# Delta-rule and convolution token mixer followed by a 32-expert top-4 MoE

A Trainium2 kernel in raw Bass, and a series of changes to it. Each change is traced through the code, then its result is given.

The kernel issues explicit instructions on five queues and orders them with semaphores. A token mixer runs first, with convolution and delta-rule heads over 16 meta tokens and 256 tokens; routing then picks four of 32 experts per token. Each expert runs one main block of 64 slots and, where it has more tokens, up to three overflow blocks under `If`: the tensor queue gathers, projects and scatters, while the scalar and vector queues empty PSUM and apply the gated activation. The sync queue refills two gate/up slots in `ring` and one down slot. The `MAIN` and `OVER` tables map each step of block `n` to a semaphore and a count, and `ovi` holds each expert's overflow count, first block index and last block index.

## The inputs

The reference program's inputs, by name, type and shape:

~~~text
x: float32 [1, 256, 1024]
meta_tokens: float32 [16, 1024]
norm_mix_g: float32 [1, 1024]
w_in: float32 [1, 1024, 3080]
conv_qkv_w: float32 [1, 4, 1536]
a_log: float32 [1, 4]
dt_bias: float32 [1, 4]
dn_norm_g: float32 [1, 128]
w_dn_out: float32 [1, 512, 1024]
b_glu: float32 [1, 1024]
conv_dw_w: float32 [1, 31, 512]
conv_dw_b: float32 [1, 512]
conv_ln_g: float32 [1, 512]
conv_ln_b: float32 [1, 512]
w_conv_out: float32 [1, 512, 1024]
b_conv_out: float32 [1, 1024]
w_merge: float32 [1, 1024, 2048]
b_merge: float32 [1, 2048]
w_out: float32 [1, 1024, 1024]
norm_ffn_g: float32 [1, 1024]
w_router: float32 [1, 1024, 32]
b_router: float32 [1, 32]
w_gate_up: float32 [1, 32, 1024, 2048]
b_gate_up: float32 [1, 32, 2048]
w_down: float32 [1, 32, 1024, 1024]
b_down: float32 [1, 32, 1024]
final_norm_g: float32 [1024]
~~~

## The kernel

This version passes the check below. Parts that the changes do not touch are left out, as marked.

~~~python
from contextlib import ExitStack
import numpy as np
import concourse.bass as bass
from concourse import mybir
F32 = mybir.dt.float32
I32 = mybir.dt.int32
ACT = mybir.ActivationFunctionType
ALU = mybir.AluOpType
AX = mybir.AxisListType.X
P = 128
D = 1024
KT = D // P
TOK = 256
NT = TOK // P
META = 16
SEQ = META + TOK
H = 4
HW_ = H * P
TAPS = 4
CT = 4
WIDE = 31
PAD = WIDE - 1 - META
E = 32
TOPK = 4
FT = 8
SLOTS = 64
BLOCKS = TOK // SLOTS
EPS = 1e-6
LN_EPS = 1e-5
UNITS = [(META, 0), (P, META), (P, META + P)]
C_TAP = 0
C_BGLU = C_TAP + TAPS * 3 * H
C_DWB = C_BGLU + 2 * CT
C_LNG = C_DWB + CT
C_LNB = C_LNG + CT
C_BCONV = C_LNB + CT
C_BMERGE = C_BCONV + KT
C_NMIX = C_BMERGE + 2 * KT
C_NFFN = C_NMIX + KT
C_DN = C_NFFN + KT
N_COLS = C_DN + 1
Q0, K0, V0 = 0, 4, 8
GB0, GA0, GO0, MG0 = 12, 16, 20, 24
N_PROJ = 40
PROJ_BANKS = 3
TABW = 2 * FT + 2 * NT
def build(nc, x, meta_tokens, norm_mix_g, w_in, conv_qkv_w, a_log, dt_bias, dn_norm_g, w_dn_out,
# ... lines 48 to 50 left out
    with ExitStack() as ctx:
        def sb(name, shape, dt=F32):
            return ctx.enter_context(nc.sbuf_tensor(name, shape, dt))
        def sem(name):
            return ctx.enter_context(nc.semaphore(name))
        GU = 2 * FT * P
# ... lines 57 to 63 left out
            def take(*shape):
                n = int(np.prod(shape))
                v = area[:, at[0]:at[0] + n]
                at[0] += n
                assert at[0] <= limit
                if len(shape) == 2:
                    return v.rearrange("p (a b) -> p a b", a=shape[0])
                if len(shape) == 3:
                    return v.rearrange("p (a b c) -> p a b c", a=shape[0], b=shape[1])
                return v
# ... lines 74 to 120 left out
        t2 = aT[:, 1, :, :].rearrange("p a b -> p (a b)")
        moeW = carve(0, 7808)
        hN = moeW(NT, D)
        gu_s = moeW(2 * FT * SLOTS)
        tS = moeW(FT, 2, SLOTS)
        sg = moeW(FT, SLOTS)
        hid = moeW(FT, SLOTS)
        xg = moeW(KT, SLOTS)
        y_s = moeW(512)
        hid_o = moeW(FT, SLOTS)
        og = moeW(NT, P)
        pT = moeW(2, TOK)
        oh = moeW(NT, SLOTS)
        hid_end = NT * D + 2 * FT * SLOTS + 2 * FT * SLOTS + 3 * FT * SLOTS
        bd = work[:, hid_end:hid_end + D]
        nov = sg[:, :, :].rearrange("p a b -> p (a b)")[0:E, 0:3 * P].rearrange("p (a c) -> p a c", a=3)
        gT = hid[:, :, :].rearrange("p a b -> p (a b)")[0:E, 0:TOK]
        tS_flat = tS[:, :, :, :].rearrange("p a b c -> p (a b c)")
        xg_o = tS_flat[:, 0:512].rearrange("p (k s) -> p k s", k=KT)
        y_o = gu_s[:, 0:512]
        pT_o = gu_s[:, 512:512 + TOK]
        acc = sb("acc", [P, NT, D])
        ident = sb("ident", [P, P])
        ones = sb("ones", [P, P])
        tri = sb("tri", [P, P])
        tris = sb("tris", [P, P])
        iota = sb("iota", [P, TOK])
        cols = sb("cols", [P, N_COLS])
        dwc = sb("dwc", [P, WIDE * CT])
        tab = sb("tab", [P, E, TABW])
        tabE = sb("tabE", [P, 2, TABW])
        ovi = sb("ovi", [P, 3, E], I32)
        ab = sb("ab", [P, 3, 2 * H])
        tok_s = sb("tok_s", [P, 12, 3, H])
# ... lines 155 to 159 left out
        msk = sb("msk", [P, NT, E])
        gat = sb("gat", [P, NT, E])
        top = sb("top", [P, NT, 8])
        topi = sb("topi", [P, NT, 8], mybir.dt.uint32)
# ... lines 164 to 166 left out
        psum = ctx.enter_context(nc.psum_tensor("psum", [P, 8, 512], F32))
        pb = [psum[:, i, :] for i in range(8)]
        def heads(b, n=P, parts=P):
            return pb[b][0:parts, 0:H * n].rearrange("p (h c) -> p h c", h=H)
        s_x, s_meta, s_rows, s_small, s_bd = sem("x_in"), sem("meta_in"), sem("rows_in"), sem("small_in"), sem("bd_in")
        s_bgu, s_wab, s_wr, s_gf = sem("bgu_in"), sem("wab_in"), sem("wr_in"), sem("gf_in")
        s_mixw = [sem("mixw_in0"), sem("mixw_in1")]
# ... lines 174 to 209 left out
        MAIN = dict(oh=(m_oh, 4, 0), ga=(m_ga, 1, 0), pt=(m_pt, 1, 0), xg=(m_xg, 1, 0), ptc=(m_ptc, 1, 0), gu=(m_gu, KT // 2, KT // 2 - 1),
# ... lines 211 to 213 left out
        PE_N, DVE_N, ACT_N = 7, 14, 4
        OVER = dict(ga=(o_pe, PE_N, 0), gu=(o_pe, PE_N, 1), t=(o_pe, PE_N, 2), pt=(o_pe, PE_N, 3), y=(o_pe, PE_N, 4),
                    sc=(o_pe, PE_N, 5), oh=(o_dve, DVE_N, 0), xg=(o_dve, DVE_N, 4), ev=(o_dve, DVE_N, 5), tb=(o_dve, DVE_N, 6),
                    g=(o_dve, DVE_N, 8), up=(o_dve, DVE_N, 9), a=(o_dve, DVE_N, 10), hid=(o_dve, DVE_N, 11),
                    add=(o_dve, DVE_N, 12), ea=(o_act, ACT_N, 0), ptc=(o_act, ACT_N, 1), sig=(o_act, ACT_N, 2), ye=(o_act, ACT_N, 3))
        def wait(eng, S, step, n, times=1):
            s, by_block, before = S[step]
            eng.wait_ge(s, n * by_block + (before + times))
        N_LVL = 7
        lvl_units = [[u for u in range(3) if (1 << l) < UNITS[u][0]] for l in range(N_LVL)]
        XB = {1: 3, 2: 5, 0: 7}
        YB = {1: 4, 2: 6, 0: 7}
        def small_at(u, what):
            n, _ = UNITS[u]
            b = {"x": XB, "y": YB, "yt": XB}[what][u]
            o = {"x": 0, "y": 64, "yt": 128}[what] if u == 0 else 0
            return pb[b][0:n, o:o + H * n].rearrange("p (h c) -> p h c", h=H)
# ... lines 231 to 243 left out
        N_MIX = 14
        def wait_mixw(eng, g):
            eng.wait_ge(s_mixw[g % 2], 16 * (g // 2 + 1))
        block = ctx.enter_context(nc.Block())
        @block.sync
        def _(sp):
            def load_gate_up(e, s, q):
                dst = ring[:, (s * KT + 2 * q) * GU:(s * KT + 2 * q + 2) * GU].rearrange("p (k n) -> p k n", k=2)
                src = w_gate_up[0][e].rearrange("(q k p) n -> q p k n", p=P, k=2)[q]
                sp.dma_start(dst, src).then_inc(s_gu[s][q], 16)
            def load_down(e):
                for q in range(4):
                    dst = ring[:, DN0 + 2 * q * D:DN0 + 2 * (q + 1) * D].rearrange("p (k n) -> p k n", k=2)
                    src = w_down[0][e].rearrange("(q k p) n -> q p k n", p=P, k=2)[q]
                    sp.dma_start(dst, src).then_inc(s_dn[q], 16)
# ... lines 259 to 268 left out
            sp.wait_ge(s_oa, 2)
            sp.dma_start(bd[0:E, :], b_down[0]).then_inc(s_bd, 16)
            for q in (0, 1):
                load_gate_up(0, 0, q)
# ... lines 273 to 279 left out
            load_gate_up(1, 1, 0)
            sp.wait_ge(s_wo, 4)
            load_gate_up(1, 1, 1)
            load_gate_up(1, 1, 2)
            load_down(0)
            sp.wait_ge(s_lg, NT)
            load_gate_up(1, 1, 3)
            def load_next(e, s):
                sp.wait_ge(m_gu, (KT // 2) * e + 1)
                sp.sem_inc(s_over, 1)
                more = sp.value_load(ovi[0:1, 0, bass.ds(e, 1)], min_val=0, max_val=BLOCKS - 1)
                with sp.If(more > 0):
                    last = sp.value_load(ovi[0:1, 2, bass.ds(e, 1)], min_val=0, max_val=E * BLOCKS)
                    wait(sp, OVER, "gu", last)
                    sp.sem_inc(s_over, 1)
                for q in range(KT // 2):
                    sp.wait_ge(m_gu, (KT // 2) * e + (q + 1))
                    sp.sem_inc(s_over, 1)
                    load_gate_up(e + 2, s, q)
                sp.wait_ge(m_y, e + 1)
                load_down(e + 1)
            sp.wait_ge(s_ovv, 2)
            with sp.Fori(0, E // 2 - 1) as i:
                for s in range(2):
                    load_next(2 * i + s, s)
            sp.wait_ge(m_y, E - 1)
            load_down(E - 1)
            sp.dma_start(gu_w[0][0][:, 0:D], final_norm_g.rearrange("(a d) -> a d", a=1).to_broadcast([P, D])).then_inc(s_gf, 16)
            for t in range(NT):
                sp.wait_ge(s_f4, t + 1)
                sp.dma_start(out[0][t * P:(t + 1) * P, :], acc[:, t, :]).then_inc(s_out, 16)
            sp.wait_ge(s_out, 16 * NT)
        @block.gpsimd
        def _(pool):
            steps = [0]
            def link(ins):
                steps[0] += 1
                ins.then_inc(s_pool, 1)
                pool.wait_ge(s_pool, steps[0])
# ... lines 319 to 321 left out
            pool.wait_ge(s_const, 3)
            link(pool.memset(ident[:, :], 0.0))
            pool.affine_select(out=ident[:, :], in_=ident[:, :], compare_op=ALU.not_equal, fill=1.0, base=0,
                               pattern=[[-1, P]], channel_multiplier=1).then_inc(s_const, 1)
            pool.affine_select(out=tri[:, :], in_=ones[:, :], compare_op=ALU.is_ge, fill=0.0, base=0,
                               pattern=[[1, P]], channel_multiplier=-1).then_inc(s_const, 1)
            pool.affine_select(out=tris[:, :], in_=ones[:, :], compare_op=ALU.is_gt, fill=0.0, base=0,
                               pattern=[[1, P]], channel_multiplier=-1).then_inc(s_const, 1)
            link(pool.memset(lvl[:, :, :], 0.0))
# ... lines 331 to 342 left out
        def _(sc):
            steps = [0]
            def step(ins):
                steps[0] += 1
                ins.then_inc(act, 1)
            def settle():
                sc.wait_ge(act, steps[0])
            def rows(dst, src):
                sc.dma_start(dst, src).then_inc(s_rows, 16)
# ... lines 352 to 466 left out
            for t in range(NT):
                sc.wait_ge(s_msk, t + 1)
                nc.scalar.activation(gat[:, t, :], lg[:, t, :], ACT.Exp, bias=st[:, 16 + t:17 + t]).then_inc(s_ex, 1)
            def gu_copy(S, n):
                wait(sc, S, "gu", n)
                nc.scalar.activation(gu_s[:, 0:512], pb[0][:, :], ACT.Copy).then_inc(S["ea"][0], 1)
            def pt_copy(S, n, dst):
                wait(sc, S, "pt", n)
                nc.scalar.activation(dst, pb[5][:, 0:TOK], ACT.Copy).then_inc(S["ptc"][0], 1)
            def sigmoid(S, n):
                wait(sc, S, "g", n)
                nc.scalar.activation(sg[:, :, :], tS[:, :, 0, :], ACT.Sigmoid, scale=1.702).then_inc(S["sig"][0], 1)
            def y_copy(S, n, dst):
                wait(sc, S, "y", n)
                nc.scalar.activation(dst, pb[5][:, :], ACT.Copy).then_inc(S["ye"][0], 1)
            def expert(e, j, first, last):
                gu_copy(MAIN, e)
                sigmoid(MAIN, e)
                if not last:
                    pt_copy(MAIN, e + 1, pT[:, 1 - j, :])
                more = sc.value_load(ovi[0:1, 0, bass.ds(e, 1)], min_val=0, max_val=BLOCKS - 1)
                for b in range(1, BLOCKS):
                    with sc.If(more > b - 1):
                        n = sc.value_load(ovi[0:1, 1, bass.ds(e, 1)], min_val=0, max_val=E * BLOCKS) + (b - 1)
                        gu_copy(OVER, n)
                        pt_copy(OVER, n, pT_o)
                        sigmoid(OVER, n)
                        y_copy(OVER, n, y_o)
                if first:
                    sc.wait_ge(s_bm, 4)
                else:
                    sc.wait_ge(m_sc, 2 * e)
                y_copy(MAIN, e, y_s)
            pt_copy(MAIN, 0, pT[:, 0, :])
            sc.wait_ge(s_gtt, 1)
            nc.scalar.activation(gT[:, :], pb[1][0:E, 0:TOK], ACT.Copy).then_inc(s_gtv, 1)
            sc.wait_ge(s_ovv, 2)
            for e in (0, 1):
                expert(e, e, e == 0, False)
            with sc.Fori(1, E // 2 - 1) as i:
                for j in (0, 1):
                    expert(2 * i + j, j, False, False)
# ... lines 509 to 514 left out
            nc.scalar.activation(st[:, 22:24], st[:, 20:22], ACT.Sqrt, bias=eps[:, 0:1], scale=1.0 / D).then_inc(s_f3, 1)
        @block.tensor
        def _(pe):
            def mm(o, l, r, a=True, z=True, **kw):
                return nc.tensor.matmul(o, l, r, start=a, stop=z, **kw)
            pe.wait_ge(s_const, 4)
            pe.wait_ge(s_rows, 16 * 11)
            nc.tensor.transpose(pb[0][:, 0:N_COLS], rowsA[0:N_COLS, :], ident[0:N_COLS, 0:N_COLS]).then_inc(s_ptr, 1)
            nc.tensor.transpose(pb[1][:, 0:WIDE * CT], rowsB[0:WIDE * CT, :], ident[0:WIDE * CT, 0:WIDE * CT]).then_inc(s_ptr, 1)
            pe.wait_ge(s_cols, 2)
            for k in range(KT):
                if k == 0:
                    pe.wait_ge(s_xn, 3)
                for n, c0 in UNITS:
                    src = xmn[0:META, k * P:(k + 1) * P] if n == META else xn[:, (c0 - META) // P, k * P:(k + 1) * P]
                    last = nc.tensor.transpose(pb[k][:, c0:c0 + n], src, ident[0:n, 0:n])
                last.then_inc(s_ht, 1)
            pe.wait_ge(s_ha, KT // 2)
            pe.wait_ge(s_hv, KT // 2)
            def freed(i):
                for first, s in ((MG0, s_gate), (GO0, s_go), (GA0, s_ga), (GB0, s_gb), (0, s_conv)):
                    if i >= first:
                        pe.wait_ge(s, i - first + 1)
                        return
            def project(i):
                if i >= PROJ_BANKS:
                    freed(i - PROJ_BANKS)
                g = i // 4
                wait_mixw(pe, g)
                _, w = mix_group(g)
                c0 = META if i >= GO0 else 0
                for k in range(KT):
                    last = mm(pb[i % PROJ_BANKS][:, 0:SEQ - c0], w[:, k, (i % 4) * P:(i % 4 + 1) * P], hnT[:, k, c0:SEQ],
                              k == 0, k == KT - 1)
                last.then_inc(s_proj, 1)
            def l2_sum(i):
                if i >= 4:
                    pe.wait_ge(s_l2r, i - 3)
                mm(pb[3 + i % 4][:, 0:SEQ], ones[:, :], tmpB[:, i % H, :]).then_inc(s_l2, 1)
# ... lines 554 to 623 left out
            def fill(count):
                for _ in range(count):
                    if nxt[0] < N_PROJ:
                        project(nxt[0])
                        nxt[0] += 1
# ... lines 629 to 713 left out
            for c in range(2):
                wait_mixw(pe, 12 + c)
                _, w = mix_group(12 + c)
                for t in range(NT):
                    for k in range(KT):
                        if c == 0 and t == 0:
                            pe.wait_ge(s_yv, k + 1)
                        last = mm(pb[2 + 2 * c + t][:, :], yT[:, k, t * P:(t + 1) * P], w[:, k, :], k == 0, k == KT - 1)
                    last.then_inc(s_wo, 1)
            pe.wait_ge(s_r4, 2)
            for k in range(KT):
                for t in range(NT):
                    last = nc.tensor.transpose(pb[k][:, t * P:(t + 1) * P], hN[:, t, k * P:(k + 1) * P], ident[:, :])
                last.then_inc(s_r5, 1)
            pe.wait_ge(s_wr, 16)
# ... lines 729 to 734 left out
            pe.wait_ge(s_msk, 4)
            mm(pb[2][:, 0:E], tris[:, :], msk[:, 0, :])
            mm(pb[2][:, E:2 * E], tris[:, :], msk[:, 1, :], True, False)
            mm(pb[2][:, E:2 * E], ones[:, :], msk[:, 0, :], False, True).then_inc(s_pos, 1)
            for t in range(NT):
                last = mm(pb[3][0:E, 0:P], msk[:, t, :], ones[:, :], t == 0, t == NT - 1)
            last.then_inc(s_pos, 1)
            def gather(S, n):
                wait(pe, S, "oh", n, 2 * NT)
                for k in range(KT):
                    for t in range(NT):
                        last = mm(pb[4][:, k * SLOTS:(k + 1) * SLOTS], hN[:, t, k * P:(k + 1) * P], oh[:, t, :], t == 0, t == NT - 1)
                last.then_inc(S["ga"][0], 1)
            def turn_pt(S, n):
                for t in range(NT):
                    last = nc.tensor.transpose(pb[5][:, t * P:(t + 1) * P], og[:, t, :], ident[:, :])
                last.then_inc(S["pt"][0], 1)
            def gate_up(S, n, j, src, arrived):
                wait(pe, S, "xg", n)
                for k in range(KT):
                    if arrived is not None and k % 2 == 0:
                        pe.wait_ge(s_gu[j][k // 2], arrived)
                    for c in range(2):
                        mm(pb[c][0:SLOTS, :], src[:, k, :], gu_w[j][k][:, c * 512:(c + 1) * 512], k == 0, k == KT - 1)
                        last = mm(pb[c][SLOTS:P, :], src[:, k, :], gu_w[j][k][:, D + c * 512:D + (c + 1) * 512], k == 0, k == KT - 1)
                    if S is MAIN and k % 2 or k == KT - 1:
                        last.then_inc(S["gu"][0], 1)
            def turn_gu(S, n):
                wait(pe, S, "ea", n)
                wait(pe, S, "ev", n)
                for f in range(FT):
                    last = nc.tensor.transpose(pb[2 + f // 4][:, (f % 4) * P:(f % 4 + 1) * P], gu_s[:, f * P:(f + 1) * P], ident[:, :])
                last.then_inc(S["t"][0], 1)
            def down(S, n, hid, arrived):
                wait(pe, S, "hid", n)
                for f in range(FT):
                    if f % 2 == 0:
                        pe.wait_ge(s_dn[f // 2], arrived)
                    for c in range(2):
                        last = mm(pb[5][c * SLOTS:(c + 1) * SLOTS, :], hid[:, f, :], dn_w[f][:, c * 512:(c + 1) * 512], f == 0, f == FT - 1)
                last.then_inc(S["y"][0], 1)
            def scatter(S, n, t, w, y):
                for c in range(2):
                    r = slice(c * SLOTS, (c + 1) * SLOTS)
                    last = mm(pb[6 + c][:, :], w[r, t * P:(t + 1) * P], y[r, :])
                last.then_inc(S["sc"][0], 1)
            def output_biases():
                pe.wait_ge(s_ovv, 2)
                pe.wait_ge(s_bd, 16)
                for t in range(NT):
                    for c in range(2):
                        if t == 1:
                            pe.wait_ge(s_bv, c + 1)
                        mm(pb[6 + c][:, :], gT[:, t * P:(t + 1) * P], bd[0:E, c * 512:(c + 1) * 512]).then_inc(s_bm, 1)
            def expert(e, i, j, first, second, last_e):
                gate_up(MAIN, e, j, xg, 16 * (i + 1))
                if first:
                    output_biases()
                else:
                    pe.wait_ge(m_ye, e)
                    if second:
                        pe.wait_ge(s_bv, 4)
                    else:
                        pe.wait_ge(m_add, 2 * e - 2)
                    scatter(MAIN, e - 1, 0, pT[:, 1 - j, :], y_s)
                turn_gu(MAIN, e)
                if not last_e:
                    gather(MAIN, e + 1)
                if not first:
                    pe.wait_ge(m_add, 2 * e - 1)
                    scatter(MAIN, e - 1, 1, pT[:, 1 - j, :], y_s)
                if not last_e:
                    turn_pt(MAIN, e + 1)
                    pe.wait_ge(m_ptc, e + 2)
                more = pe.value_load(ovi[0:1, 0, bass.ds(e, 1)], min_val=0, max_val=BLOCKS - 1)
                for b in range(1, BLOCKS):
                    with pe.If(more > b - 1):
                        n = pe.value_load(ovi[0:1, 1, bass.ds(e, 1)], min_val=0, max_val=E * BLOCKS) + (b - 1)
                        gather(OVER, n)
                        gate_up(OVER, n, j, xg_o, None)
                        turn_gu(OVER, n)
                        turn_pt(OVER, n)
                        wait(pe, OVER, "ptc", n)
                        down(OVER, n, hid_o, 16 * (e + 1))
                        wait(pe, OVER, "ye", n)
                        if first:
                            pe.wait_ge(s_bv, 4)
                        else:
                            pe.wait_ge(m_add, 2 * e)
                        scatter(OVER, n, 0, pT_o, y_o)
                        wait(pe, OVER, "add", n, 1)
                        scatter(OVER, n, 1, pT_o, y_o)
                        wait(pe, OVER, "add", n, 2)
                down(MAIN, e, hid, 16 * (e + 1))
            gather(MAIN, 0)
            turn_pt(MAIN, 0)
            for t in range(NT):
                last = nc.tensor.transpose(pb[1][0:E, t * P:(t + 1) * P], gat[:, t, :], ident[:, :])
            last.then_inc(s_gtt, 1)
            pe.wait_ge(s_nov, 1)
            mm(pb[6][:, 0:E], nov[:, 2, :], ident[0:E, 0:E])
            mm(pb[6][:, E:2 * E], nov[:, 2, :], tris[0:E, 0:E])
            mm(pb[6][:, 2 * E:3 * E], nov[:, 2, :], tri[0:E, 0:E]).then_inc(s_ov, 1)
            pe.wait_ge(s_gtv, 1)
            pe.wait_ge(m_ptc, 1)
            for e in (0, 1):
                expert(e, 0, e, e == 0, e == 1, False)
            with pe.Fori(1, E // 2 - 1) as i:
                for j in (0, 1):
                    expert(2 * i + j, i, j, False, False, False)
            for e in (E - 2, E - 1):
                expert(e, e // 2, e % 2, False, False, e == E - 1)
            pe.wait_ge(m_ye, E)
            for t in range(NT):
                pe.wait_ge(m_add, 2 * (E - 1) + t)
                scatter(MAIN, E - 1, t, pT[:, 1, :], y_s)
        @block.vector
        def _(v):
            steps = [0]
            def step(ins):
                steps[0] += 1
                ins.then_inc(dve, 1)
            def settle():
                v.wait_ge(dve, steps[0])
            V = nc.vector
# ... lines 860 to 870 left out
            for t in range(NT):
                V.tensor_scalar(xn[:, t, :], acc[:, t, :], st[:, 4 + t:5 + t], None, ALU.mult).then_inc(s_xn, 1)
            V.tensor_scalar(xmn[0:META, :], xm[0:META, :], st[0:META, 6:7], None, ALU.mult).then_inc(s_xn, 1)
            v.wait_ge(s_cols, 2)
            for k in range(1, KT, 2):
                v.wait_ge(s_ht, k + 1)
                V.tensor_scalar(hnT[:, k, :], pb[k % 8][:, 0:SEQ], cols[:, C_NMIX + k:C_NMIX + k + 1], None, ALU.mult).then_inc(s_hv, 1)
            def short_conv(i):
                v.wait_ge(s_proj, i + 1)
                src = pb[i % PROJ_BANKS]
                dst = qkv[:, i, :]
                tap = lambda j: cols[:, C_TAP + j * 3 * H + i:C_TAP + j * 3 * H + i + 1]
                step(V.tensor_scalar(dst, src[:, 0:SEQ], tap(TAPS - 1), None, ALU.mult))
                for s in range(1, TAPS):
                    settle()
# ... lines 886 to 891 left out
            def silu(r):
                v.wait_ge(s_sgq, r + 1)
                v.wait_ge(s_conv, 4 * r + 4)
                V.tensor_tensor(qkv[:, 4 * r:4 * r + 4, :], qkv[:, 4 * r:4 * r + 4, :], tmpA, ALU.mult).then_inc(s_silu, 1)
            def l2_norm(i):
                v.wait_ge(s_l2r, i + 1)
                if i == 0:
                    v.wait_ge(s_silu, 3)
                step(V.reciprocal(tmpA[:, i % H, :], tmpA[:, i % H, :]))
                settle()
                r = qkv[:, i, :]
                if i < H:
                    V.scalar_tensor_tensor(out=r, in0=r, scalar=float(P) ** -0.5, in1=tmpA[:, i % H, :], op0=ALU.mult, op1=ALU.mult).then_inc(s_qkn, 1)
                else:
                    V.tensor_tensor(r, r, tmpA[:, i % H, :], ALU.mult).then_inc(s_qkn, 1)
# ... lines 907 to 909 left out
            for g in range(2):
                V.tensor_copy(tab[:, :, g:2 * FT:2],
                              pb[7][:, g * FT * E:(g + 1) * FT * E].rearrange("p (f e) -> p e f", f=FT)).then_inc(s_tab, 1)
            silu(0)
            for i in range(4, 8):
# ... lines 915 to 930 left out
            V.scalar_tensor_tensor(out=az, in0=z, scalar=-1.0, in1=z, op0=ALU.mult, op1=ALU.max).then_inc(s_abv, 1)
            V.tensor_scalar(z, z, 0.0, None, ALU.max).then_inc(s_abv, 1)
            for i in range(2 * H):
                l2_norm(i)
# ... lines 935 to 971 left out
            for u, (n, c0) in enumerate(UNITS):
                v.wait_ge(s_game, u + 1)
                g3 = gam[0:n, u, :, 0:n]
                V.tensor_tensor(g3, g3, tri[0:n, 0:n].unsqueeze(1).to_broadcast([n, H, n]), ALU.mult).then_inc(s_gamm, 1)
            for u, (n, c0) in enumerate(UNITS):
                i3 = ident[0:n, 0:n].unsqueeze(1).to_broadcast([n, H, n])
                step(V.tensor_copy(inv[0:n, u, :, 0:n], i3))
                V.tensor_copy(invT[0:n, u, :, 0:n], i3).then_inc(s_lyv, 1)
            for u, (n, c0) in enumerate(UNITS):
                v.wait_ge(s_kt, 2 * u + 1)
                kb_ = 3 if u % 2 == 0 else 5
                for h in range(H):
                    V.tensor_scalar(kB[0:n, u, h, :], heads(kb_, P, n)[:, h, :], bg[0:n, u, h:h + 1], None, ALU.mult).then_inc(s_ktv, 1)
            v.wait_ge(s_gre, 2)
            for u in (1, 2):
                n, c0 = UNITS[u]
                V.tensor_tensor(qdec[:, u - 1, :, :], qkv[:, 0:H, c0:c0 + n], growE[:, :, c0:c0 + n], ALU.mult).then_inc(s_qd, 1)
            def go(i):
                v.wait_ge(s_gosig, i + 1)
                V.tensor_tensor(sgo[:, i, :], pb[(GO0 + i) % PROJ_BANKS][:, 0:TOK], scr2[:, i, :], ALU.mult).then_inc(s_go, 1)
# ... lines 992 to 1095 left out
            for t in range(NT):
                V.tensor_scalar(hN[:, t, :], acc[:, t, :], st[:, 14 + t:15 + t], None, ALU.mult).then_inc(s_r4, 1)
            for k in range(1, KT, 2):
                v.wait_ge(s_r5, k + 1)
                V.tensor_scalar(hn2T[:, k, :], pb[k][:, 0:TOK], cols[:, C_NFFN + k:C_NFFN + k + 1], None, ALU.mult).then_inc(s_hv, 1)
            for t in range(NT):
                v.wait_ge(s_lg, t + 1)
# ... lines 1103 to 1105 left out
                settle()
                V.tensor_scalar(st[:, 16 + t:17 + t], top[:, t, 0:1], -1.0, None, ALU.mult).then_inc(s_msk, 1)
            v.wait_ge(s_const, 7)
            for t in range(NT):
# ... lines 1110 to 1114 left out
            for t in range(NT):
                for k in range(TOPK):
                    idx = topf[:, t, k:k + 1]
                    if k == 0:
                        step(V.tensor_scalar(msk[:, t, :], iota[:, 0:E], idx, None, ALU.is_equal))
                    else:
                        settle()
                        ins = V.scalar_tensor_tensor(out=msk[:, t, :], in0=iota[:, 0:E], scalar=idx, in1=msk[:, t, :],
                                                     op0=ALU.is_equal, op1=ALU.add)
                        if k < TOPK - 1:
                            step(ins)
                        else:
                            ins.then_inc(s_msk, 1)
            v.wait_ge(s_msk, 4)
            v.wait_ge(s_ex, 2)
            for t in range(NT):
                step(V.tensor_tensor_reduce(out=gat[:, t, :], in0=gat[:, t, :], in1=msk[:, t, :], scale=1.0, scalar=0.0,
                                            op0=ALU.mult, op1=ALU.add, accum_out=st[:, 18 + t:19 + t]))
            settle()
            step(V.reciprocal(st[:, 18:20], st[:, 18:20]))
            settle()
            for t in range(NT):
                V.tensor_scalar(gat[:, t, :], gat[:, t, :], st[:, 18 + t:19 + t], None, ALU.mult).then_inc(s_gt, 1)
            v.wait_ge(s_gt, 2)
            for t in range(NT):
                step(V.tensor_copy(tab[:, :, 2 * FT + NT + t], gat[:, t, :]))
            v.wait_ge(s_pos, 2)
            for t in range(NT):
                step(V.scalar_tensor_tensor(out=lg2[:, t, :], in0=pb[2][:, t * E:(t + 1) * E], scalar=1.0, in1=msk[:, t, :], op0=ALU.add, op1=ALU.mult))
            settle()
            for t in range(NT):
                step(V.tensor_scalar(tab[:, :, 2 * FT + t], lg2[:, t, :], -1.0, None, ALU.add))
            settle()
            v.wait_ge(s_tab, 2)
            gain = cols[:, C_NFFN:C_NFFN + KT].unsqueeze(2).to_broadcast([P, KT, SLOTS])
            def stage(e, n, j):
                V.tensor_copy(tabE[:, j, :], tab[:, bass.ds(e, 1), :].rearrange("p a b -> p (a b)")).then_inc(m_te, 1)
                v.wait_ge(m_te, n + 1)
            def onehots(S, b, j):
                row = iota[:, b * SLOTS:(b + 1) * SLOTS]
                for t in range(NT):
                    slot = tabE[:, j, 2 * FT + t:2 * FT + t + 1]
                    gate = tabE[:, j, 2 * FT + NT + t:2 * FT + NT + t + 1]
                    V.tensor_scalar(oh[:, t, :], row, slot, None, ALU.is_equal).then_inc(S["oh"][0], 1)
                    V.tensor_scalar(og[:, t, :].rearrange("p (a s) -> p a s", a=2), row.unsqueeze(1).to_broadcast([P, 2, SLOTS]),
                                    slot, gate, ALU.is_equal, ALU.mult).then_inc(S["oh"][0], 1)
            def xg_copy(S, n, dst):
                wait(v, S, "ga", n)
                V.tensor_tensor(dst, pb[4].rearrange("p (k s) -> p k s", k=KT), gain, ALU.mult).then_inc(S["xg"][0], 1)
            def gu_copy(S, n):
                wait(v, S, "gu", n)
                V.tensor_copy(gu_s[:, 512:1024], pb[1]).then_inc(S["ev"][0], 1)
            def bias_clip(S, n, j):
                wait(v, S, "t", n)
                bias = tabE[:, j, 0:2 * FT].rearrange("p (f g) -> p f g", g=2)
                for b in range(2):
                    f = slice(b * FT // 2, (b + 1) * FT // 2)
                    V.tensor_tensor(tS[:, f, :, :], pb[2 + b].rearrange("p (f g s) -> p f g s", f=FT // 2, g=2),
                                    bias[:, f, :].unsqueeze(3).to_broadcast([P, FT // 2, 2, SLOTS]), ALU.add).then_inc(S["tb"][0], 1)
                wait(v, S, "tb", n, 2)
                V.tensor_scalar(tS[:, :, 0, :], tS[:, :, 0, :], 7.0, None, ALU.min).then_inc(S["g"][0], 1)
                V.tensor_scalar(tS[:, :, 1, :], tS[:, :, 1, :], 7.0, -7.0, ALU.min, ALU.max).then_inc(S["up"][0], 1)
            def swiglu(S, n, hid):
                wait(v, S, "up", n)
                V.scalar_tensor_tensor(out=hid[:, :, :], in0=tS[:, :, 1, :], scalar=1.0, in1=tS[:, :, 0, :],
                                       op0=ALU.add, op1=ALU.mult).then_inc(S["a"][0], 1)
                wait(v, S, "a", n)
                wait(v, S, "sig", n)
                V.tensor_tensor(hid[:, :, :], hid[:, :, :], sg[:, :, :], ALU.mult).then_inc(S["hid"][0], 1)
            def add(S, n, t):
                wait(v, S, "sc", n, t + 1)
                a = acc[:, t, :].rearrange("p (c d) -> p c d", c=2)
                V.tensor_tensor(a, a, psum[:, 6:8, :], ALU.add).then_inc(S["add"][0], 1)
            def add_output_biases():
                for t in range(NT):
                    for c in range(2):
                        v.wait_ge(s_bm, 2 * t + c + 1)
                        a = acc[:, t, c * 512:(c + 1) * 512]
                        V.tensor_tensor(a, a, pb[6 + c], ALU.add).then_inc(s_bv, 1)
                v.wait_ge(s_bv, 4)
            def expert(e, j, first, last):
                if not last:
                    stage(e + 1, e + 1, 1 - j)
                    v.wait_ge(m_pt, e + 1)
                    onehots(MAIN, 0, 1 - j)
                gu_copy(MAIN, e)
                if first:
                    add_output_biases()
                else:
                    add(MAIN, e - 1, 0)
                bias_clip(MAIN, e, j)
                if not last:
                    xg_copy(MAIN, e + 1, xg)
                swiglu(MAIN, e, hid)
                if not first:
                    add(MAIN, e - 1, 1)
                    v.wait_ge(m_add, 2 * e)
                more = v.value_load(ovi[0:1, 0, bass.ds(e, 1)], min_val=0, max_val=BLOCKS - 1)
                for b in range(1, BLOCKS):
                    with v.If(more > b - 1):
                        n = v.value_load(ovi[0:1, 1, bass.ds(e, 1)], min_val=0, max_val=E * BLOCKS) + (b - 1)
                        v.wait_ge(m_pt, e + (1 if last else 2))
                        wait(v, MAIN, "hid", e)
                        onehots(OVER, b, j)
                        xg_copy(OVER, n, xg_o)
                        gu_copy(OVER, n)
                        bias_clip(OVER, n, j)
                        swiglu(OVER, n, hid_o)
                        for t in range(NT):
                            add(OVER, n, t)
                        wait(v, OVER, "add", n, 2)
                        v.sem_inc(s_over, 1)
            stage(0, 0, 0)
            onehots(MAIN, 0, 0)
            for b in range(1, BLOCKS):
                step(V.tensor_scalar(nov[:, b - 1, :], pb[3][0:E, 0:P], float(SLOTS * b), None, ALU.is_gt))
            settle()
            step(V.tensor_tensor(nov[:, 0, :], nov[:, 0, :], nov[:, 1, :], ALU.add))
            settle()
            V.tensor_tensor(nov[:, 2, :], nov[:, 0, :], nov[:, 2, :], ALU.add).then_inc(s_nov, 1)
            xg_copy(MAIN, 0, xg)
            v.wait_ge(s_ov, 1)
            V.tensor_copy(ovi[:, 0:2, :], pb[6][:, 0:2 * E].rearrange("p (a e) -> p a e", a=2)).then_inc(s_ovv, 1)
            V.tensor_scalar(ovi[:, 2, :], pb[6][:, 2 * E:3 * E], 1.0, 0.0, ALU.subtract, ALU.max).then_inc(s_ovv, 1)
            v.wait_ge(s_ovv, 2)
            for e in (0, 1):
                expert(e, e, e == 0, False)
            with v.Fori(1, E // 2 - 1) as i:
                for j in (0, 1):
                    expert(2 * i + j, j, False, False)
            for e in (E - 2, E - 1):
                expert(e, e % 2, False, e == E - 1)
            for t in range(NT):
                add(MAIN, E - 1, t)
            v.wait_ge(s_f3, 1)
            step(V.reciprocal(st[:, 22:24], st[:, 22:24]))
# ... lines 1251 to 1256 left out
_INS = ['x', 'meta_tokens', 'norm_mix_g', 'w_in', 'conv_qkv_w', 'a_log', 'dt_bias', 'dn_norm_g', 'w_dn_out',
# ... lines 1258 to 1260 left out
_OUT = (1, 256, 1024)
def kernel(**inputs):
# ... lines 1263 to 1268 left out
    for name in _INS:
        a = _np.ascontiguousarray(inputs[name])
        arrays[f"in_{name}"] = a
        args.append(nc.dram_tensor(f"in_{name}", a.shape, _mybir.dt.from_np(a.dtype), kind="ExternalInput").ap())
    args.append(nc.dram_tensor("out_0", _OUT, _mybir.dt.float32, kind="ExternalOutput").ap())
# ... lines 1274 to 1277 left out
~~~

## The check

Each version is built for the chip and then run in the instruction-level simulator with its race detector on. The run must end, and the outputs must be finite and agree with the reference within bounds. A version can fail by a data race (a PSUM bank conflict among them), a semaphore race, a deadlock, NaN or inf, wrong values, a read of memory that it has not written, or a refusal by the build. The simulator fills memory that was never written with NaN and refuses most reads of bytes that still belong to an earlier tile.

## Change 1, to the kernel above

~~~diff
--- before.py
+++ after.py
@@ -127,7 +127,7 @@
         hid = moeW(FT, SLOTS)
         xg = moeW(KT, SLOTS)
         y_s = moeW(512)
-        hid_o = moeW(FT, SLOTS)
+        moeW(D - 512)
         og = moeW(NT, P)
         pT = moeW(2, TOK)
         oh = moeW(NT, SLOTS)
@@ -288,8 +288,8 @@
                 sp.wait_ge(m_gu, (KT // 2) * e + 1)
                 sp.sem_inc(s_over, 1)
                 more = sp.value_load(ovi[0:1, 0, bass.ds(e, 1)], min_val=0, max_val=BLOCKS - 1)
+                last = sp.value_load(ovi[0:1, 2, bass.ds(e, 1)], min_val=0, max_val=E * BLOCKS)
                 with sp.If(more > 0):
-                    last = sp.value_load(ovi[0:1, 2, bass.ds(e, 1)], min_val=0, max_val=E * BLOCKS)
                     wait(sp, OVER, "gu", last)
                     sp.sem_inc(s_over, 1)
                 for q in range(KT // 2):
@@ -297,12 +297,21 @@
                     sp.sem_inc(s_over, 1)
                     load_gate_up(e + 2, s, q)
                 sp.wait_ge(m_y, e + 1)
+                sp.sem_inc(s_over, 1)
+                with sp.If(more > 0):
+                    wait(sp, OVER, "y", last)
+                    sp.sem_inc(s_over, 1)
                 load_down(e + 1)
             sp.wait_ge(s_ovv, 2)
             with sp.Fori(0, E // 2 - 1) as i:
                 for s in range(2):
                     load_next(2 * i + s, s)
             sp.wait_ge(m_y, E - 1)
+            more = sp.value_load(ovi[0:1, 0, E - 2:E - 1], min_val=0, max_val=BLOCKS - 1)
+            with sp.If(more > 0):
+                last = sp.value_load(ovi[0:1, 2, E - 2:E - 1], min_val=0, max_val=E * BLOCKS)
+                wait(sp, OVER, "y", last)
+                sp.sem_inc(s_over, 1)
             load_down(E - 1)
             sp.dma_start(gu_w[0][0][:, 0:D], final_norm_g.rearrange("(a d) -> a d", a=1).to_broadcast([P, D])).then_inc(s_gf, 16)
             for t in range(NT):
@@ -484,6 +493,11 @@
                 sigmoid(MAIN, e)
                 if not last:
                     pt_copy(MAIN, e + 1, pT[:, 1 - j, :])
+                if first:
+                    sc.wait_ge(s_bm, 4)
+                else:
+                    sc.wait_ge(m_sc, 2 * e)
+                y_copy(MAIN, e, y_s)
                 more = sc.value_load(ovi[0:1, 0, bass.ds(e, 1)], min_val=0, max_val=BLOCKS - 1)
                 for b in range(1, BLOCKS):
                     with sc.If(more > b - 1):
@@ -492,11 +506,6 @@
                         pt_copy(OVER, n, pT_o)
                         sigmoid(OVER, n)
                         y_copy(OVER, n, y_o)
-                if first:
-                    sc.wait_ge(s_bm, 4)
-                else:
-                    sc.wait_ge(m_sc, 2 * e)
-                y_copy(MAIN, e, y_s)
             pt_copy(MAIN, 0, pT[:, 0, :])
             sc.wait_ge(s_gtt, 1)
             nc.scalar.activation(gT[:, :], pb[1][0:E, 0:TOK], ACT.Copy).then_inc(s_gtv, 1)
@@ -765,10 +774,10 @@
                 for f in range(FT):
                     last = nc.tensor.transpose(pb[2 + f // 4][:, (f % 4) * P:(f % 4 + 1) * P], gu_s[:, f * P:(f + 1) * P], ident[:, :])
                 last.then_inc(S["t"][0], 1)
-            def down(S, n, hid, arrived):
+            def down(S, n, arrived):
                 wait(pe, S, "hid", n)
                 for f in range(FT):
-                    if f % 2 == 0:
+                    if arrived is not None and f % 2 == 0:
                         pe.wait_ge(s_dn[f // 2], arrived)
                     for c in range(2):
                         last = mm(pb[5][c * SLOTS:(c + 1) * SLOTS, :], hid[:, f, :], dn_w[f][:, c * 512:(c + 1) * 512], f == 0, f == FT - 1)
@@ -806,6 +815,7 @@
                 if not last_e:
                     turn_pt(MAIN, e + 1)
                     pe.wait_ge(m_ptc, e + 2)
+                down(MAIN, e, 16 * (e + 1))
                 more = pe.value_load(ovi[0:1, 0, bass.ds(e, 1)], min_val=0, max_val=BLOCKS - 1)
                 for b in range(1, BLOCKS):
                     with pe.If(more > b - 1):
@@ -813,9 +823,10 @@
                         gather(OVER, n)
                         gate_up(OVER, n, j, xg_o, None)
                         turn_gu(OVER, n)
+                        pe.wait_ge(m_ye, e + 1)
                         turn_pt(OVER, n)
                         wait(pe, OVER, "ptc", n)
-                        down(OVER, n, hid_o, 16 * (e + 1))
+                        down(OVER, n, None)
                         wait(pe, OVER, "ye", n)
                         if first:
                             pe.wait_ge(s_bv, 4)
@@ -825,7 +836,6 @@
                         wait(pe, OVER, "add", n, 1)
                         scatter(OVER, n, 1, pT_o, y_o)
                         wait(pe, OVER, "add", n, 2)
-                down(MAIN, e, hid, 16 * (e + 1))
             gather(MAIN, 0)
             turn_pt(MAIN, 0)
             for t in range(NT):
@@ -1174,7 +1184,7 @@
                 wait(v, S, "tb", n, 2)
                 V.tensor_scalar(tS[:, :, 0, :], tS[:, :, 0, :], 7.0, None, ALU.min).then_inc(S["g"][0], 1)
                 V.tensor_scalar(tS[:, :, 1, :], tS[:, :, 1, :], 7.0, -7.0, ALU.min, ALU.max).then_inc(S["up"][0], 1)
-            def swiglu(S, n, hid):
+            def swiglu(S, n):
                 wait(v, S, "up", n)
                 V.scalar_tensor_tensor(out=hid[:, :, :], in0=tS[:, :, 1, :], scalar=1.0, in1=tS[:, :, 0, :],
                                        op0=ALU.add, op1=ALU.mult).then_inc(S["a"][0], 1)
@@ -1205,7 +1215,7 @@
                 bias_clip(MAIN, e, j)
                 if not last:
                     xg_copy(MAIN, e + 1, xg)
-                swiglu(MAIN, e, hid)
+                swiglu(MAIN, e)
                 if not first:
                     add(MAIN, e - 1, 1)
                     v.wait_ge(m_add, 2 * e)
@@ -1219,7 +1229,7 @@
                         xg_copy(OVER, n, xg_o)
                         gu_copy(OVER, n)
                         bias_clip(OVER, n, j)
-                        swiglu(OVER, n, hid_o)
+                        swiglu(OVER, n)
                         for t in range(NT):
                             add(OVER, n, t)
                         wait(v, OVER, "add", n, 2)
~~~

The change runs the main `down` and its `y_copy` before an expert's overflow blocks, lets those blocks reuse `hid` in place of `hid_o`, and makes `load_down` wait for the overflow `y` steps. Two things are to be checked: whether every `down` has read `hid` before the next `swiglu` rewrites it, and whether `dn_w` is refilled only after the expert's last overflow `down` has read it.

`swiglu` writes `hid` on the vector queue and `down` reads it on the tensor queue. Before an overflow `swiglu`, `bias_clip(OVER, n, j)` waits for step `t`, raised by `turn_gu(OVER, n)`, which the tensor queue issues after `down(MAIN, e, 16 * (e + 1))`. The Trainium skill's TensorE page says matmuls complete in program order, so that count shows the main `down` finished. After an overflow block, `add(OVER, n, t)` waits for `sc`, which lies behind that block's `down`, so the next `swiglu` also finds `hid` free. In `pb[5]`, `pe.wait_ge(m_ye, e + 1)` holds `turn_pt(OVER, n)` until the main result is copied, and the scalar queue makes that copy before its overflow work.

Each overflow block adds 7 to `o_pe`, and `y` is the fifth. `ovi[:, 2, :]` is the inclusive sum through `tri` less 1, so where `more > 0`, `last` is expert `e`'s final block. `load_down(e + 1)` follows `m_y` at e + 1 and, if `more > 0`, `o_pe` at 7·last + 5. The lines before `load_down(E - 1)` repeat this for expert 30.

Verdict: it passes the check.

Result: the version passed the check.

## Change 2, on top of change 1

~~~diff
--- before.py
+++ after.py
@@ -828,25 +828,17 @@
                         wait(pe, OVER, "ptc", n)
                         down(OVER, n, None)
                         wait(pe, OVER, "ye", n)
-                        if first:
-                            pe.wait_ge(s_bv, 4)
-                        else:
+                        if not first:
                             pe.wait_ge(m_add, 2 * e)
                         scatter(OVER, n, 0, pT_o, y_o)
                         wait(pe, OVER, "add", n, 1)
                         scatter(OVER, n, 1, pT_o, y_o)
                         wait(pe, OVER, "add", n, 2)
+            pe.wait_ge(s_ovv, 1)
             gather(MAIN, 0)
             turn_pt(MAIN, 0)
-            for t in range(NT):
-                last = nc.tensor.transpose(pb[1][0:E, t * P:(t + 1) * P], gat[:, t, :], ident[:, :])
-            last.then_inc(s_gtt, 1)
-            pe.wait_ge(s_nov, 1)
-            mm(pb[6][:, 0:E], nov[:, 2, :], ident[0:E, 0:E])
-            mm(pb[6][:, E:2 * E], nov[:, 2, :], tris[0:E, 0:E])
-            mm(pb[6][:, 2 * E:3 * E], nov[:, 2, :], tri[0:E, 0:E]).then_inc(s_ov, 1)
-            pe.wait_ge(s_gtv, 1)
             pe.wait_ge(m_ptc, 1)
+            pe.wait_ge(s_bv, 4)
             for e in (0, 1):
                 expert(e, 0, e, e == 0, e == 1, False)
             with pe.Fori(1, E // 2 - 1) as i:
@@ -1151,6 +1143,8 @@
             v.wait_ge(s_pos, 2)
             for t in range(NT):
                 step(V.scalar_tensor_tensor(out=lg2[:, t, :], in0=pb[2][:, t * E:(t + 1) * E], scalar=1.0, in1=msk[:, t, :], op0=ALU.add, op1=ALU.mult))
+            for b in range(1, BLOCKS):
+                step(V.tensor_scalar(nov[:, b - 1, :], pb[3][0:E, 0:P], float(SLOTS * b), None, ALU.is_gt))
             settle()
             for t in range(NT):
                 step(V.tensor_scalar(tab[:, :, 2 * FT + t], lg2[:, t, :], -1.0, None, ALU.add))
~~~

The change removes the tensor queue's `gat` transposes and `nov` matmuls, adds early waits on `s_ovv` and `s_bv`, and computes the `nov` comparisons earlier as well. Two things are to be checked: whether `s_gtt` and `s_ov` are raised for the queues that wait on them, and whether `s_ovv` and `s_bv` can reach the awaited counts without work queued behind those waits.

The scalar queue has `sc.wait_ge(s_gtt, 1)` before it copies `gT`, and the vector queue has `v.wait_ge(s_ov, 1)` before it writes `ovi`. The deleted transposes of `gat` raised `s_gtt`, and the deleted product with `tri` raised `s_ov`. Both waits have lost their producers. Computing the `nov` comparisons earlier raises neither.

`s_ovv` gets its two counts from the vector queue's two writes of `ovi`. Ahead of them on that queue stands `xg_copy(MAIN, 0, xg)`, which waits for the first `ga`. `gather(MAIN, 0)` raises it, and on the tensor queue that call now follows `pe.wait_ge(s_ovv, 1)`. The tensor queue holds at `s_ovv` = 0, needing 1; the vector queue holds at `m_ga` = 0, needing 1. Each producer lies behind the other's wait, so the circle is closed.

This circle is met first, because `xg_copy` precedes the `s_ov` wait and the scalar queue is already held in `pt_copy(MAIN, 0, pT[:, 0, :])`. `pe.wait_ge(s_bv, 4)` is another fault further on: `s_bv` follows `s_bm`, which `output_biases` raises only inside `expert`, behind that wait.

Verdict: it deadlocks.

Result: the version deadlocked.

~~~text
DeadlockException: Deadlock detected!
simulate(): machine quiescent with 11 timeline(s) still parked — deadlock:
  Core 0: DVE waits for PE, PE waits for DVE.
  The program has branches, so an instruction said to be still to come may never run.
  Core 0: DVE is stuck at I-6182 (TensorTensor, kernel.py:1167): m_gathered (Sem225) is 0 and must be >= 1. PE I-2497 (Matmult, kernel.py:528) would add 1, but comes 16 instructions after I-2481, where PE is stuck; 5 more instructions would add to it.
  Core 0: PE is stuck at I-2481 (EventSemaphore, just before kernel.py:528): tables_ready (Sem219) is 0 and must be >= 1. DVE I-6184 (TensorCopy, kernel.py:1241) would add 1, but comes 1 instruction after I-6182, where DVE is stuck; 1 more instruction would add to it.
[cut]
~~~

## Change 3, on top of change 1

~~~diff
--- before.py
+++ after.py
@@ -766,8 +766,7 @@
                     for c in range(2):
                         mm(pb[c][0:SLOTS, :], src[:, k, :], gu_w[j][k][:, c * 512:(c + 1) * 512], k == 0, k == KT - 1)
                         last = mm(pb[c][SLOTS:P, :], src[:, k, :], gu_w[j][k][:, D + c * 512:D + (c + 1) * 512], k == 0, k == KT - 1)
-                    if S is MAIN and k % 2 or k == KT - 1:
-                        last.then_inc(S["gu"][0], 1)
+                last.then_inc(S["gu"][0], 1)
             def turn_gu(S, n):
                 wait(pe, S, "ea", n)
                 wait(pe, S, "ev", n)
@@ -787,23 +786,11 @@
                     r = slice(c * SLOTS, (c + 1) * SLOTS)
                     last = mm(pb[6 + c][:, :], w[r, t * P:(t + 1) * P], y[r, :])
                 last.then_inc(S["sc"][0], 1)
-            def output_biases():
-                pe.wait_ge(s_ovv, 2)
-                pe.wait_ge(s_bd, 16)
-                for t in range(NT):
-                    for c in range(2):
-                        if t == 1:
-                            pe.wait_ge(s_bv, c + 1)
-                        mm(pb[6 + c][:, :], gT[:, t * P:(t + 1) * P], bd[0:E, c * 512:(c + 1) * 512]).then_inc(s_bm, 1)
             def expert(e, i, j, first, second, last_e):
                 gate_up(MAIN, e, j, xg, 16 * (i + 1))
-                if first:
-                    output_biases()
-                else:
+                if not first:
                     pe.wait_ge(m_ye, e)
-                    if second:
-                        pe.wait_ge(s_bv, 4)
-                    else:
+                    if not second:
                         pe.wait_ge(m_add, 2 * e - 2)
                     scatter(MAIN, e - 1, 0, pT[:, 1 - j, :], y_s)
                 turn_gu(MAIN, e)
~~~

The change makes `gate_up` raise its `gu` semaphore once per call, and removes `output_biases` with its call and the tensor queue's `s_bv` waits in the main path. Two things are to be checked: whether `m_gu` reaches the counts that `gu_copy` and `load_next` wait for, and whether `s_bm` reaches the counts that `add_output_biases` and the first main `y_copy` need.

`MAIN` gives `gu` as `(m_gu, KT // 2, KT // 2 - 1)`, so `wait(sc, S, "gu", n)` asks for 4n + 3 + 1, which is 4 for expert 0. The edited `gate_up` raises the semaphore once, after its loop over `k`, so `m_gu` stands at 1 when expert 0's call ends.

The scalar queue holds at `gu_copy(MAIN, 0)` with 1 of 4. With `output_biases` gone, the tensor queue goes straight to `turn_gu(MAIN, e)`, whose `wait(pe, S, "ea", n)` needs the first count from that same `gu_copy`. The next main `gate_up` belongs to expert 1, behind `turn_gu`, so `m_gu` stays at 1. Tensor waits for scalar and scalar for tensor. If expert 0 has no overflow block, `load_next` passes quarter 0 at count 1 and holds at quarter 1, which needs 2.

`s_bm` was raised by the four matmuls in `output_biases`. Without them `add_output_biases` cannot reach its first count, and `sc.wait_ge(s_bm, 4)` before the first main `y_copy` cannot pass. This second fault comes later: on the vector and the scalar queue alike, `gu_copy(MAIN, e)` stands ahead of the `s_bm` wait.

Verdict: it deadlocks.

Result: the version deadlocked.

~~~text
DeadlockException: Deadlock detected!
simulate(): machine quiescent with 14 timeline(s) still parked — deadlock:
  Core 0: PE waits for ACT, ACT waits for PE.
  The program has branches, so an instruction said to be still to come may never run.
  Core 0: PE is stuck at I-2545 (EventSemaphore, just before kernel.py:774): m_gu_act (Sem230) is 0 and must be >= 1. ACT I-636 (Activation, kernel.py:481) would add 1, but ACT is stuck at it; 5 more instructions would add to it.
  Core 0: ACT is stuck at I-636 (Activation, kernel.py:481
~~~
